# A change to a kernel

A Trainium2 kernel in Tile for eight cores. Each change is traced through the code before it is run; then its result is given, and at the end why.

## The inputs

From the reference program:

~~~python
D_MODEL = 1024
BATCH = 1
SEQ = 2048
DEPTH = 2
CTX_LEN = 256
GRID_W = 64
Q_BLOCK = 128
ROPE_THETA = 10000.0
EPS = 1e-6
MLA_HEADS = 6
MLA_Q_RANK = 256
MLA_KV_RANK = 128
MLA_NOPE = 64
MLA_ROPE = 32
MLA_V = 64
MLA_WIDTH = MLA_HEADS * MLA_V
GQA_HEADS = 6
GQA_KV_HEADS = 2
GQA_HEAD_DIM = 64
GQA_WIDTH = GQA_HEADS * GQA_HEAD_DIM
CONV_CH = 256
CONV_K = 31
MIX_WIDTH = MLA_WIDTH + GQA_WIDTH + CONV_CH
L_MLA_KV = 0
L_MLA_KR = L_MLA_KV + MLA_KV_RANK
L_GQA_K = L_MLA_KR + MLA_ROPE
L_GQA_V = L_GQA_K + GQA_KV_HEADS * GQA_HEAD_DIM
KV_COLS = L_GQA_V + GQA_KV_HEADS * GQA_HEAD_DIM
OFF_MLA_Q = 0
OFF_KV = OFF_MLA_Q + MLA_Q_RANK
OFF_GQA_Q = OFF_KV + KV_COLS
OFF_CONV = OFF_GQA_Q + GQA_WIDTH
OFF_GATE = OFF_CONV + 2 * CONV_CH
IN_COLS = OFF_GATE + MIX_WIDTH
kernel_name = "hybrid_mla_gqa_conformer_dit"
_drawn_inputs = setup_float32
def setup_float32(seed: int = 0) -> dict:
    key = jax.random.key(0)
    ks = jax.random.split(key, 24)
    f32 = jnp.float32
    nrm = lambda k, shape, s: jax.random.normal(k, shape, f32) * s
    L, D = DEPTH, D_MODEL
    return {
        'x': nrm(ks[0], (BATCH, SEQ, D), 1.0),
        'c': nrm(ks[1], (BATCH, D), 1.0),
        'ctx': nrm(ks[2], (BATCH, CTX_LEN, D), 1.0),
        'c_ctx': nrm(ks[3], (D,), 1.0),
        'norm_w': 1.0 + nrm(ks[4], (L, D), 0.05),
        'w_mod': nrm(ks[5], (L, D, 3 * D), 0.5 * D ** -0.5),
        'b_mod': nrm(ks[6], (L, 3 * D), 0.02),
        'w_in': nrm(ks[7], (L, D, IN_COLS), D ** -0.5),
        'mla_q_norm': 1.0 + nrm(ks[8], (L, MLA_Q_RANK), 0.05),
        'mla_w_uq': nrm(ks[9], (L, MLA_Q_RANK, MLA_HEADS * (MLA_NOPE + MLA_ROPE)), MLA_Q_RANK ** -0.5),
        'mla_kv_norm': 1.0 + nrm(ks[10], (L, MLA_KV_RANK), 0.05),
        'mla_w_ukv': nrm(ks[11], (L, MLA_KV_RANK, MLA_HEADS * (MLA_NOPE + MLA_V)), MLA_KV_RANK ** -0.5),
        'gqa_q_norm': 1.0 + nrm(ks[12], (L, GQA_HEAD_DIM), 0.05),
        'gqa_k_norm': 1.0 + nrm(ks[13], (L, GQA_HEAD_DIM), 0.05),
        'conv_dw_w': nrm(ks[14], (L, CONV_K, CONV_CH), CONV_K ** -0.5),
        'conv_dw_b': nrm(ks[15], (L, CONV_CH), 0.02),
        'conv_ln_w': 1.0 + nrm(ks[16], (L, CONV_CH), 0.05),
        'conv_ln_b': nrm(ks[17], (L, CONV_CH), 0.02),
        'conv_pw_w': nrm(ks[18], (L, CONV_CH, CONV_CH), CONV_CH ** -0.5),
        'conv_pw_b': nrm(ks[19], (L, CONV_CH), 0.02),
        'w_out': nrm(ks[20], (L, MIX_WIDTH, D), MIX_WIDTH ** -0.5),
        'final_norm_w': 1.0 + nrm(ks[21], (D,), 0.05),
    }
def setup_float32(seed=0):
    import zlib
    import numpy as np
    out = dict(_drawn_inputs(seed))
    spreads = {}
    factors = {'ctx': 8.0,
     'c_ctx': 7.48,
     'norm_w': 8.0,
     'b_mod': 6.087,
     'mla_q_norm': 8.0,
     'mla_w_uq': 4.122,
     'mla_kv_norm': 8.0,
     'gqa_q_norm': 8.0,
     'gqa_k_norm': 8.0,
     'conv_dw_b': 8.0,
     'conv_ln_w': 8.0,
     'conv_ln_b': 8.0,
     'conv_pw_b': 8.0}
    for name, (base, spread) in spreads.items():
        noise = np.random.default_rng([zlib.crc32(name.encode()), seed]).standard_normal(out[name].shape)
        drawn = base * np.exp(spread * noise) if base else spread * noise
        out[name] = __import__('jax').numpy.asarray(drawn.astype(out[name].dtype))
    for name, factor in factors.items():
        out[name] = (out[name] * factor).astype(out[name].dtype)
    return out
def setup_inputs():
    return {k: jnp.asarray(v).astype(jnp.bfloat16) for k, v in setup_float32(0).items()}
~~~

## The kernel

This version passes the check below. Parts that the changes do not touch are left out, as marked.

~~~python
import numpy as np
import concourse.bass as bass
from concourse import mybir
from concourse.masks import make_identity
F32, F16, BF16 = mybir.dt.float32, mybir.dt.float16, mybir.dt.bfloat16
AF, ALU, AX = mybir.ActivationFunctionType, mybir.AluOpType, mybir.AxisListType
ALL = ("core_a", "core_b", "hbm")
GROUPS = [list(range(8))]
EPS = 1e-6
KONE = 64.0
def input_shard_spec():
    return {
# ... lines 13 to 35 left out
TILES = [(0, 128), (128, 128), (256, 32)]
def kernel(tc, ins, outs):
    nc = tc.nc
    out = outs[0]
    V, S, P, T, SY = nc.vector, nc.scalar, nc.gpsimd, nc.tensor, nc.sync
    pid = nc.partition_id()
    from contextlib import ExitStack
    es = ExitStack()
    with es:
        cst = es.enter_context(tc.sbuf_pool(name="cst", bufs=1))
        wp = es.enter_context(tc.sbuf_pool(name="wp", bufs=1))
        st = es.enter_context(tc.sbuf_pool(name="st", bufs=2))
        kp = es.enter_context(tc.sbuf_pool(name="kp", bufs=2))
        dr = es.enter_context(tc.tile_pool(name="dr", bufs=1, space=bass.MemoryType.DRAM))
        pp = es.enter_context(tc.psum_pool(name="pp", bufs=2))
        cnt = [0]
        def ps_mm(dtype=F32, free=512):
            cnt[0] += 1
            return pp.tile([128, free], dtype, name=f"mm{cnt[0]}", tag="mm", bufs=4)
        def ps_big():
            cnt[0] += 1
            return pp.tile([128, 1024], F32, name=f"big{cnt[0]}", tag="big")
        def ps_o(dtype=F32, free=512):
            cnt[0] += 1
            return pp.tile([128, free], dtype, name=f"po{cnt[0]}", tag="mm", bufs=4)
# ... lines 61 to 73 stand in the diff
                slot, size, bufs = SLOT[tag]
                es_ = mybir.dt.size(dtype)
                free = int(np.prod(shape[1:]))
                t = st.tile([128, size // es_], dtype, name=f"{tag}{cnt[0]}", tag=slot, bufs=bufs)
                v = t[0:shape[0], 0:free]
                if len(shape) == 3:
                    v = v.rearrange("p (a b) -> p a b", b=shape[2])
                return v
            return st.tile(shape, dtype, name=f"{tag}{cnt[0]}", tag=tag, bufs=bufs)
        id32 = cst.tile([128, 128], F32, name="id32")
        id16 = cst.tile([128, 128], F16, name="id16")
        idb = cst.tile([128, 128], BF16, name="idb")
        make_identity(nc, id32[:])
        V.tensor_copy(id16[:], id32[:])
        V.tensor_copy(idb[:], id32[:])
        mhalf = cst.tile([128, 16], F32, name="mhalf")
        V.memset(mhalf[:], -0.5)
        vec = cst.tile([102, 128], BF16, name="vec")
        row = {}
        at = 0
        for nm, n in (("c", 8), ("c_ctx", 8), ("norm_w", 16), ("b_mod", 48), ("mla_q_norm", 4),
                      ("mla_kv_norm", 2), ("conv_dw_b", 4), ("conv_ln_w", 4), ("conv_ln_b", 4), ("conv_pw_b", 4)):
            ap = ins[nm]
            flat = ap[:] if len(ap.shape) == 1 else ap[:, :].flatten()
            S.dma_start(out=vec[at:at + n, :], in_=flat.rearrange("(r p) -> r p", p=128))
            row[nm] = at
            at += n
        dww = cst.tile([124, 128], BF16, name="dww")
        S.dma_start(out=dww[:], in_=ins["conv_dw_w"][:, :, :].flatten().rearrange("(r p) -> r p", p=128))
        wmt = wp.tile([128, 8, 1024], BF16, name="wmt", tag="w_out", bufs=1)
        wm = [wmt[:].rearrange("p a b -> p (a b)")[:, l * 3072:(l + 1) * 3072].rearrange("p (k n) -> p k n", k=8) for l in range(2)]
        for l in range(2):
            SY.dma_start(out=wm[l], in_=ins["w_mod"][l, :, :].rearrange("(k p) n -> p k n", p=128))
        x = [cst.tile([n, 1024], F32, name=f"x{i}") for i, (o, n) in enumerate(TILES)]
        xb = [stile([n, 1024], BF16, f"xb{i}", bufs=1) for i, (o, n) in enumerate(TILES)]
        SY.dma_start(out=xb[0][:], in_=ins["x"][0, 0:128, :])
        SY.dma_start(out=xb[1][:], in_=ins["x"][0, 128:256, :])
        SY.dma_start(out=xb[2][:], in_=ins["ctx"][0, :, :])
        WG = ((256, 672), (1056, 1184, 1312, 1440), (1184, 1312, 1440, 1568), (0, 256), (672, 1056),
              (1568, 1952), (1952, 2336), (2336, 2592))
        def load_weights(l):
            src = ins["w_in"][l, :, :].rearrange("(k p) n -> p k n", p=128)
            wmap = {}
# ... lines 117 to 123 stand in the diff
                        wmap[a, b] = (w, at_ - a)
                        at_ += b - a
            def get(k, a, b):
                for (x0, x1), (w, sh) in wmap.items():
# ... lines 128 to 139 stand in the diff
        def load_wout(l):
            wo = wp.tile([128, 8, 1024], BF16, name=f"wo{l}", tag="w_out", bufs=1)
            SY.dma_start(out=wo[:], in_=ins["w_out"][l, :, :].rearrange("(k p) n -> p k n", p=128))
            return wo
        wts = load_weights(0)
        rope = cst.tile([128, 3, 192], F32, name="rope")
        rtab = nc.inline_tensor(_rope_tables(), name="rope_tab")
        P.dma_start(out=rope[:], in_=rtab[bass.ds(pid * 3, 3), :, :].rearrange("t p f -> p t f"))
# ... lines 148 to 155 stand in the diff
        pv = ps_mm(BF16, 1024)
        T.transpose(pv[:, 0:102], vec[:], idb[0:102, 0:102])
        V.tensor_copy(VT[:], pv[:, 0:102])
        DWT = cst.tile([128, 2, 31, 2], F32, name="DWT")
        pv = ps_mm(BF16, 1024)
        T.transpose(pv[:, 0:124], dww[:], idb[0:124, 0:124])
        V.tensor_scalar(DWT[:].rearrange("p l t c -> p (l t c)"), pv[:, 0:124], 0.5, None, op0=ALU.mult)
        cc = VT[:, 0:16]
        th = cst.tile([128, 16], F32, name="cth")
        S.activation(th[:], cc, AF.Tanh, scale=0.5)
        sc = cst.tile([128, 16], F32, name="csc")
        V.scalar_tensor_tensor(sc[:], th[:], 1.0, cc, op0=ALU.add, op1=ALU.mult)
        V.tensor_scalar(sc[:], sc[:], 0.5, None, op0=ALU.mult)
        s4 = cst.tile([128, 8, 4], F16, name="s4")
        scv = sc[:].rearrange("p (s k) -> p k s", s=2)
        V.tensor_copy(s4[:, :, 0:2], scv)
        V.tensor_tensor(s4[:, :, 2:4], scv, s4[:, :, 0:2], op=ALU.subtract)
        modS = cst.tile([128, 3, 2, 2], F32, name="modS")
        modR = cst.tile([128, 8, 12], F32, name="modR")
        for l in range(2):
            pm = ps_mm()
            for j in range(3):
                for k in range(8):
                    T.matmul(pm[:, j * 4:j * 4 + 4], wm[l][:, k, j * 128:(j + 1) * 128], s4[:, k, :],
# ... lines 180 to 183 left out
            V.tensor_tensor(modS[:, :, l, :], pmv[:, :, 2:4], tmpm[:], op=ALU.add)
        def allgather(dst, src, pattern):
            with tc.collective(replica_groups=GROUPS, shared_outs=[dst], sems=1) as cc_:
                (recv,) = cc_.sems
                inc = cc_.remote_dma_broadcast_einops(dst, src, remote_sem=recv, repeat=pattern)
                cc_.wait_inc(recv, inc, acquire=[dst])
        allgather(modR[:], modS[:].rearrange("p j l s -> p (j l s)"), "R p f -> S p R f")
        MB = cst.tile([128, 24, 2, 2], F32, name="MB")
        modv = modR[:].rearrange("p r (j l s) -> p (r j) l s", j=3, l=2)
        bm = VT[:, row["b_mod"]:row["b_mod"] + 48].rearrange("p (l k) -> p k l", l=2)
        for s in range(2):
            V.tensor_tensor(MB[:, :, :, s], modv[:, :, :, s], bm, op=ALU.add)
        G = cst.tile([128, 2, 2, 8], F32, name="G")
        for l in range(2):
            for s in range(2):
                V.scalar_tensor_tensor(G[:, l, s, :], MB[:, 8:16, l, s], 1.0,
                                       VT[:, row["norm_w"] + 8 * l: row["norm_w"] + 8 * l + 8],
                                       op0=ALU.add, op1=ALU.mult)
        def gate_bcast(l, s):
            gb = stile([128, 1024], F32, f"gb{s}", bufs=1)
            for hh in range(2):
                pg = ps_mm()
                for j in range(4):
                    gc = stile([128, 128], F32, "gcol")
                    V.tensor_copy(gc[:], MB[:, 16 + hh * 4 + j, l, s:s + 1].broadcast_to([128, 128]))
                    T.matmul(pg[:, j * 128:(j + 1) * 128], gc[:], id32[:], start=True, stop=True)
                S.copy(gb[:, hh * 512:(hh + 1) * 512], pg[:])
# ... lines 211 to 217 stand in the diff
        negX = [cst.tile([128, 97], F16, name=f"negX{i}") for i in range(4)]
        for z in negX:
            P.memset(z[:], 0.0)
        nx = [0]
        HR = cst.tile([128, 10, 120], F16, name="HR")
        P.memset(HR[:], 0.0)
        def layer(l, wts):
            w, uq, ukv, pw = wts
            last = l == 1
# ... lines 227 to 256 stand in the diff
                gw = gqw[:, j, l, :]
                for i in range(3):
                    V.scalar_tensor_tensor(tab[:, i, 0, :], rope[:, i, 64:128], f, gw, op0=ALU.mult, op1=ALU.mult)
                    sv = rope[:, i, 128:192].rearrange("p (a h f) -> p a h f", a=2, h=2)
                    gv = gw.rearrange("p (a h f) -> p a h f", a=2, h=2)
                    ov = tab[:, i, 1, :].rearrange("p (a h f) -> p a h f", a=2, h=2)
                    for q in range(2):
                        V.scalar_tensor_tensor(ov[:, :, q, :], sv[:, :, q, :], f, gv[:, :, 1 - q, :],
                                               op0=ALU.mult, op1=ALU.mult)
            def do_rope(src, n, nh, d, ct, stb, tag):
                A = stile([128, 6, 64], F32, "ropeA")
                B = stile([128, 6, 64], F32, "ropeB")
# ... lines 269 to 279 stand in the diff
                for k in range(8):
# ... lines 281 to 356 stand in the diff
            VX = cst.tile([128, 8, 1040], F16, name=f"VX{l}", tag="VX")
            VC = cst.tile([128, 1040], F16, name=f"VC{l}", tag="VC")
            for q in range(parts):
                allgather(KD[q][:, :, :], KS[q][:].rearrange("p h t -> p (h t)"), "R p f -> S p R f")
            allgather(VX[:], VS[:].rearrange("p a h d -> p (a h d)"), "R p f -> S p R f")
            allgather(VC[:], VCS[:].rearrange("p a h d -> p (a h d)"), "R p f -> S (R p) f")
            ntok = 256 if last else 288
            YC = stile([128, 2, 348], F16, "YC", bufs=1)
            if not last:
                P.memset(YC[:], 0.0)
            HB = stile([128, 2, 4, 15], F16, "HB", bufs=1)
            if last:
                P.memset(HB[:], 0.0)
            def chmajor(ps, a):
# ... lines 371 to 377 stand in the diff
                S.activation(th[:, 0:ntok], pg[:, 0:ntok], AF.Tanh, scale=0.5)
                V.scalar_tensor_tensor(YC[:, c, 15:271], th[:, 0:256], 1.0, pa[:, 0:256], op0=ALU.add, op1=ALU.mult)
                if not last:
                    V.scalar_tensor_tensor(YC[:, c, 301:333], th[:, 256:288], 1.0, pa[:, 256:288], op0=ALU.add, op1=ALU.mult)
            P.tensor_copy(HB[:, :, 0, :], YC[:, :, 15:30])
            P.tensor_copy(HB[:, :, 1, :], YC[:, :, 256:271])
            if not last:
                P.tensor_copy(HB[:, :, 2, :], YC[:, :, 301:316])
                P.tensor_copy(HB[:, :, 3, :], YC[:, :, 318:333])
# ... lines 387 to 434 stand in the diff
            nwts = None if last else load_weights(1)
            CV = stile([128, 2, 318], F32, "CV", bufs=1)
            for c in range(2):
                V.tensor_copy(YC[:, c, 0:15], HR[:, bass.ds(pid, 1), c * 60 + 15:c * 60 + 30].rearrange("p a t -> p (a t)"))
                V.tensor_copy(YC[:, c, 271:286], HR[:, bass.ds(pid + 2, 1), c * 60:c * 60 + 15].rearrange("p a t -> p (a t)"))
                if not last:
                    V.tensor_copy(YC[:, c, 286:301], HR[:, bass.ds(pid, 1), c * 60 + 45:c * 60 + 60].rearrange("p a t -> p (a t)"))
                    V.tensor_copy(YC[:, c, 333:348], HR[:, bass.ds(pid + 2, 1), c * 60 + 30:c * 60 + 45].rearrange("p a t -> p (a t)"))
            wd = 256 if last else 318
            def conv_tap(c, t):
                dst = CV[:, c, 0:wd]
                src = YC[:, c, t:t + wd]
                wt = DWT[:, l, t, c:c + 1]
                if t == 0:
                    bcol = row["conv_dw_b"] + 2 * l + c
                    V.tensor_scalar(dst, src, wt, VT[:, bcol:bcol + 1], op0=ALU.mult, op1=ALU.add)
                else:
                    V.scalar_tensor_tensor(dst, src, wt, dst, op0=ALU.mult, op1=ALU.add)
            taps = [(c, t) for c in range(2) for t in range(31)]
            yT = gT
            def conv_rest():
                cT = stile([128, 2, 288], F16, "cT", bufs=1)
                for i, (o, n) in enumerate(TILES[0:2] if last else TILES):
                    co = o if i < 2 else 286
                    pt = ps_mm()
                    for c in range(2):
                        T.transpose(pt[0:n, c * 128:(c + 1) * 128], CV[:, c, co:co + n], id32[:])
# ... lines 462 to 465 left out
                    rs = rstd_of(mv[0:n, 1:2], n, 1, 1.0)
                    z = stile([128, 256], F32, "z")
                    V.tensor_scalar(z[0:n], pt[0:n, 0:256], mv[0:n, 0:1], rs, op0=ALU.subtract, op1=ALU.mult)
                    pt2 = ps_mm()
                    for c in range(2):
                        T.transpose(pt2[:, c * 128:c * 128 + n], z[0:n, c * 128:(c + 1) * 128], id32[0:n, 0:n])
                    for c in range(2):
                        zz = stile([128, 128], F32, "zz")
                        lw, lb = row["conv_ln_w"] + 2 * l + c, row["conv_ln_b"] + 2 * l + c
                        V.tensor_scalar(zz[:, 0:n], pt2[:, c * 128:c * 128 + n], VT[:, lw:lw + 1], VT[:, lb:lb + 1],
                                        op0=ALU.mult, op1=ALU.add)
                        th = stile([128, 288], F32, "th")
                        S.activation(th[:, 0:n], zz[:, 0:n], AF.Tanh, scale=0.5)
                        V.scalar_tensor_tensor(cT[:, c, o:o + n], th[:, 0:n], 1.0, zz[:, 0:n], op0=ALU.add, op1=ALU.mult)
                hb = stile([128, 2], F32, "hb")
                V.tensor_scalar(hb[:], VT[:, row["conv_pw_b"] + 2 * l:row["conv_pw_b"] + 2 * l + 2], 0.5, None, op0=ALU.mult)
                for m in range(2):
                    pc = ps_mm()
                    for c in range(2):
                        T.matmul(pc[:, 0:ntok], pw[:, c, m * 128:(m + 1) * 128], cT[:, c, 0:ntok], start=(c == 0), stop=(c == 1))
                    tmp = stile([128, 288], F32, "th")
                    S.activation(tmp[:, 0:ntok], pc[:, 0:ntok], AF.Identity, bias=hb[:, m:m + 1], scale=0.25)
                    V.tensor_tensor(yT[:, 6 + m, 0:ntok], tmp[:, 0:ntok], gT[:, 6 + m, 0:ntok], op=ALU.mult)
            KT, KC = {}, {}
            def load_k(kh):
# ... lines 491 to 502 stand in the diff
            O = {}
            def new_o():
                for i, (o, n) in enumerate(TILES):
                    O[i] = stile([n, 2, 64], F16, f"O{i}")
            def finish_pair(j):
                for i, (o, n) in enumerate(TILES[0:2] if last else TILES):
                    pt = ps_o(F16, 1024)
                    T.transpose(pt[:, 0:n], O[i][:].rearrange("p h d -> p (h d)"), id16[0:n, 0:n])
                    V.tensor_tensor(yT[:, j, o:o + n], pt[:, 0:n], gT[:, j, o:o + n], op=ALU.mult)
            def kvh(h):
                return h if h < 6 else 6 + (h - 6) // 3
            def neg_row(h, mx, n, o, width):
                z = negX[nx[0] % 4]
                nx[0] += 1
                m1 = stile([128, 1], F32, "m1", bufs=4)
                V.tensor_reduce(m1[0:n], mx, axis=AX.X, op=ALU.max, negate=True)
# ... lines 519 to 537 stand in the diff
                kt = KT[kh][a_]
                if c < 16:
                    return kt[0:rows, c // 2, (c % 2) * 128:(c % 2) * 128 + 128]
                a = c - 16
                return KC[kh, a_][0:rows, a, :, :].rearrange("p r t -> p (r t)")
            def vchunk(c, kh):
                if c < 16:
                    b = (c % 2) * 520 + kh * 65
                    return VX[:, c // 2, b:b + 65]
                b = (c - 16) * 520 + kh * 65
                return VC[:, b:b + 65]
# ... lines 549 to 555 stand in the diff
                kt = KT[kvh(h)]
                pts = []
                for g in range(0, 18, 4):
                    m = min(4, 18 - g)
                    ps = ps_big()
                    for c in range(m):
                        st_mm(ps[:, c * 256:(c + 1) * 256], kt, g + c, h, 0, 256)
                    if g % 8 == 0:
                        pt = stile([128, 8, 256], BF16, "pt")
                        pts.append(pt)
                    S.activation(pt[:, g % 8:g % 8 + m, :].rearrange("p a b -> p (a b)"), ps[:, 0:m * 256], AF.Exp)
                po = ps_o()
                for c in range(18):
                    for t in range(2):
                        T.matmul(po[:, t * 65:(t + 1) * 65], pts[c // 8][:, c % 8, t * 128:(t + 1) * 128],
                                 vchunk(c, kvh(h)), start=(c == 0 and t == 0), stop=(c == 17 and t == 1),
                                 skip_group_check=True)
                rz = stile([128, 2], F32, "rz")
                V.reciprocal(rz[:], po[:, 0:130].rearrange("p (t d) -> p t d", t=2)[:, :, 64])
                for t in range(2):
                    V.tensor_scalar(O[t][:, h % 2, :], po[:, t * 65:t * 65 + 64], rz[:, t:t + 1], 0.5, op0=ALU.mult, op1=ALU.mult)
# ... lines 577 to 583 stand in the diff
                    st_mm(ps[:, a * 32:(a + 1) * 32], kt, 16 + a, h, 256, 32)
                pt = stile([128, 64], BF16, "ptc")
                S.activation(pt[:], ps[:, 0:64], AF.Exp)
                po = ps_o()
                for a in range(2):
                    T.matmul(po[0:32, 0:65], pt[:, a * 32:(a + 1) * 32], vchunk(16 + a, kvh(h)), start=(a == 0), stop=(a == 1))
                rz = stile([128, 2], F32, "rz")
                V.reciprocal(rz[0:32, 0:1], po[0:32, 64:65])
                V.tensor_scalar(O[2][:, h % 2, :], po[0:32, 0:64], rz[0:32, 0:1], 0.5, op0=ALU.mult, op1=ALU.mult)
            order = list(range(12))
# ... lines 594 to 596 left out
            for idx, h in enumerate(order):
# ... lines 598 to 604 left out
                if not last:
# ... lines 606 to 612 left out
            for i, (o, n) in enumerate(TILES[0:2] if last else TILES):
                if i != 1:
                    gb = gate_bcast(l, 0 if i < 2 else 1)
                for a in (0, 512):
                    ps = ps_mm()
                    for k in range(8):
                        T.matmul(ps[0:n, :], yT[:, k, o:o + n], wo[:, k, a:a + 512], start=(k == 0), stop=(k == 7))
                    tmp = stile([128, 512], F32, "otmp")
                    V.tensor_tensor(tmp[0:n], ps[0:n, :], gb[0:n, a:a + 512], op=ALU.mult)
                    P.tensor_tensor(x[i][:, a:a + 512], x[i][:, a:a + 512], tmp[0:n], op=ALU.add)
# ... lines 623 to 632 stand in the diff
        od = dr.tile([8, 128, 2048], BF16, name="od")
        allgather(od[:, :, :], ob[:].rearrange("p i f -> p (i f)"), "R p f -> S R p f")
        for r in range(8):
            SY.dma_start(out=out[0, r * 256:(r + 1) * 256, :].rearrange("(i p) f -> p i f", p=128),
                         in_=od[r, :, :].rearrange("p (i f) -> p i f", i=2))
~~~

## The check

Each version is built for the chip and then run in the instruction-level simulator with its race detector on. The run must end, and the outputs must be finite and agree with the reference within bounds. A version can fail by a data race, a semaphore race, a deadlock, NaN or inf, wrong values, a read of memory that it has not written, or a refusal by the build. The simulator fills memory that was never written with NaN and refuses most reads of bytes that still belong to an earlier tile. Tile gives a tile its slot at its first write; tiles of one tag take their slots in the order in which the code first writes them, while other ready work may be reordered; a deadlock over slots is found when the kernel is built. The race detector takes semaphore waits and drains, with what follows from them, as order. Queue order serves between TensorE's matmuls and transposes, except in the row-tile case below; on another engine it does not order a compute instruction's write after an earlier compute instruction's read, whatever the distance. It also counts as data races, when nothing orders them, two engines on one PSUM bank and 32-partition quadrant, reads included; two matmuls from different row tiles of one tiling mode into one bank and quadrant; and two Pool instructions in which different Q7 cores both read or both write the same 16 partitions, the cores being counted from each operand's start partition. A wait on an engine's compute instruction covers its earlier compute instructions. Most reads of SBUF or PSUM bytes last written under another tensor's name are refused, padding included.

## Change 1, to the kernel above

~~~diff
--- before.py
+++ after.py
@@ -61,13 +61,14 @@
         SLOT = {}
         for nm in ("xhat", "xb0", "xb1", "xb2", "gb0", "gb1", "ob"):
             SLOT[nm] = ("big4", 4096, 3)
-        for nm in ("kv", "sq", "qb", "sqq", "q32", "ropeA", "ropeB", "gq", "gk", "h32", "otmp", "cx", "c32", "z"):
-            SLOT[nm] = ("mid", 2560, 5)
+        for nm in ("kv", "sq", "qb", "sqq", "q32", "ropeA", "ropeB", "gq", "gk", "h32", "otmp", "cx", "c32", "z", "junk"):
+            SLOT[nm] = ("mid", 2560, 8)
         for nm in ("th", "zz"):
-            SLOT[nm] = ("sm", 1152, 3)
+            SLOT[nm] = ("sm", 1280, 4)
         for nm in ("h0", "h1", "KS0", "KS1", "pt"):
             SLOT[nm] = ("A", 4608, 5)
-        SLOT["stg0"] = SLOT["stg1"] = ("stg", 3072, 2)
+        SLOT["stg0"] = SLOT["stg1"] = ("stg", 1536, 6)
+        SLOT["fw"] = ("big4", 4096, 3)
         def stile(shape, dtype, tag, bufs=None):
             cnt[0] += 1
             if tag in SLOT:
@@ -117,7 +118,7 @@
             def load_in(gs):
                 for gi in gs:
                     g = WG[gi]
-                    w = wp.tile([128, 8, 416], BF16, name=f"w{l}_{gi}", tag="w_in", bufs=4)
+                    w = wp.tile([128, 8, 416], BF16, name=f"w{l}_{gi}", tag="w_in", bufs=3)
                     at_ = 0
                     for a, b in zip(g[::2], g[1::2]):
                         SY.dma_start(out=w[:, :, at_:at_ + b - a], in_=src[:, :, a:b])
@@ -128,12 +129,12 @@
                     if x0 <= a and b <= x1:
                         return w[:, k, a + sh:b + sh]
                 assert 0, (a, b)
-            load_in((0, 1, 2, 3))
+            load_in((0, 1, 2))
             uq = wp.tile([128, 2, 576], BF16, name=f"uq{l}", tag="uq", bufs=1)
             SY.dma_start(out=uq[:], in_=ins["mla_w_uq"][l, :, :].rearrange("(k p) n -> p k n", p=128))
             ukv = wp.tile([128, 768], BF16, name=f"ukv{l}", tag="ukv", bufs=1)
             SY.dma_start(out=ukv[:], in_=ins["mla_w_ukv"][l, :, :])
-            load_in((4, 5, 6, 7))
+            load_in((3, 4, 5, 6, 7))
             pw = wp.tile([128, 2, 256], BF16, name=f"pw{l}", tag="pw", bufs=2)
             SY.dma_start(out=pw[:], in_=ins["conv_pw_w"][l, :, :].rearrange("(k p) n -> p k n", p=128))
             return get, uq, ukv, pw
@@ -148,8 +149,6 @@
         gqw = cst.tile([128, 2, 2, 64], BF16, name="gqw")
         for j, nm in enumerate(("gqa_q_norm", "gqa_k_norm")):
             P.dma_start(out=gqw[:, j, :, :], in_=ins[nm][:, :].partition_broadcast(128))
-        fw = cst.tile([128, 1024], BF16, name="fw")
-        P.dma_start(out=fw[:], in_=ins["final_norm_w"][:].partition_broadcast(128))
         for i, (o, n) in enumerate(TILES):
             V.tensor_copy(x[i][:], xb[i][:])
         VT = cst.tile([128, 102], F32, name="VT")
@@ -211,7 +210,7 @@
             return gb
         def rstd_of(ss, n, w, scale):
             ms = stile([128, 8], F32, "ms")
-            rs = stile([128, 8], F32, "rs")
+            rs = stile([128, 8], F32, "rs", bufs=6)
             P.tensor_scalar(ms[0:n, 0:w], ss, scale, EPS, op0=ALU.mult, op1=ALU.add)
             P.tensor_tensor(rs[0:n, 0:w], ms[0:n, 0:w], mhalf[0:n, 0:w], op=ALU.pow)
             return rs[0:n, 0:w]
@@ -227,30 +226,32 @@
             hilo = l == 0
             parts = 2 if hilo else 1
             hh = [stile([128, 8, 288], F16, f"h{i}", bufs=1) for i in range(parts)]
+            xhs = []
             for i, (o, n) in enumerate(TILES):
-                s = 0 if i < 2 else 1
-                junk = stile([128, 1024], F32, "xhat")
-                ss = stile([128, 1], F32, "ss")
+                junk = stile([128, 1024], BF16, "junk", bufs=1)
+                ss = stile([128, 1], F32, "ss", bufs=3)
                 S.activation(junk[0:n, :], x[i][:], AF.Square, accum_out=ss[0:n, :])
                 rs = rstd_of(ss[0:n, :], n, 1, 1.0 / 1024)
                 xh = stile([128, 1024], F32, "xhat")
                 V.tensor_scalar(xh[0:n, :], x[i][:], rs, None, op0=ALU.mult)
-                for g in range(2):
-                    pt = ps_mm()
-                    for j in range(4):
-                        k = g * 4 + j
-                        T.transpose(pt[:, j * n:(j + 1) * n], xh[0:n, k * 128:(k + 1) * 128], id32[0:n, 0:n])
-                    h32 = stile([128, 4, 128], F32, "h32")
-                    for j in range(4):
-                        k = g * 4 + j
-                        S.activation(hh[0][:, k, o:o + n], pt[:, j * n:(j + 1) * n], AF.Identity,
+                xhs.append(xh)
+            for k in range(8):
+                pt = ps_mm()
+                for i, (o, n) in enumerate(TILES):
+                    T.transpose(pt[:, o:o + n], xhs[i][0:n, k * 128:(k + 1) * 128], id32[0:n, 0:n])
+                for s, o, n in ((0, 0, 256), (1, 256, 32)):
+                    if hilo or k % 2 == 0:
+                        S.activation(hh[0][:, k, o:o + n], pt[:, o:o + n], AF.Identity,
                                      bias=MB[:, k, l, s:s + 1], scale=G[:, l, s, k:k + 1])
-                        if hilo:
-                            V.tensor_scalar(h32[:, j, 0:n], pt[:, j * n:(j + 1) * n], G[:, l, s, k:k + 1],
-                                            MB[:, k, l, s:s + 1], op0=ALU.mult, op1=ALU.add)
-                    if hilo:
-                        V.tensor_tensor(hh[1][:, g * 4:g * 4 + 4, o:o + n], h32[:, :, 0:n],
-                                        hh[0][:, g * 4:g * 4 + 4, o:o + n], op=ALU.subtract)
+                    else:
+                        V.tensor_scalar(hh[0][:, k, o:o + n], pt[:, o:o + n], G[:, l, s, k:k + 1],
+                                        MB[:, k, l, s:s + 1], op0=ALU.mult, op1=ALU.add)
+                if hilo:
+                    h32 = stile([128, 288], F32, "h32")
+                    for s, o, n in ((0, 0, 256), (1, 256, 32)):
+                        V.tensor_scalar(h32[:, o:o + n], pt[:, o:o + n], G[:, l, s, k:k + 1],
+                                        MB[:, k, l, s:s + 1], op0=ALU.mult, op1=ALU.add)
+                    (P if k % 4 == 3 else V).tensor_tensor(hh[1][:, k, :], h32[:], hh[0][:, k, :], op=ALU.subtract)
             Cq = stile([128, 3, 2, 64], F32, "Cq", bufs=1)
             Ck = stile([128, 3, 2, 64], F32, "Ck", bufs=1)
             for tab, j, f in ((Cq, 0, 0.125), (Ck, 1, 1.0)):
@@ -269,11 +270,13 @@
                 Av, Bv = A[0:n, 0:nh, 0:d], B[0:n, 0:nh, 0:d]
                 ctb = ct.unsqueeze(1).broadcast_to([n, nh, d])
                 V.tensor_tensor(Av, src, ctb, op=ALU.mult)
-                for a in range(2):
-                    for q in range(2):
-                        lo, lo2 = a * d // 2 + q * d // 4, a * d // 2 + (1 - q) * d // 4
-                        V.tensor_tensor(Bv[:, :, lo:lo + d // 4], src[:, :, lo2:lo2 + d // 4],
-                                        stb[:, lo:lo + d // 4].unsqueeze(1).broadcast_to([n, nh, d // 4]), op=ALU.mult)
+                f = d // 4
+                sv = src.rearrange("p h (a q f) -> p h a q f", a=2, q=2)
+                bv = B[0:n, 0:nh, 0:d].rearrange("p h (a q f) -> p h a q f", a=2, q=2)
+                tv = stb.rearrange("p (a q f) -> p a q f", a=2, q=2)
+                for q in range(2):
+                    V.tensor_tensor(bv[:, :, :, q, :], sv[:, :, :, 1 - q, :],
+                                    tv[:, :, q, :].unsqueeze(1).broadcast_to([n, nh, 2, f]), op=ALU.mult)
                 V.tensor_tensor(Av, Av, Bv, op=ALU.add)
                 return Av
             def inproj(ps, o, n, a, b, k_parts):
@@ -281,76 +284,100 @@
                     for q in range(k_parts):
                         T.matmul(ps, hh[q][:, k, o:o + n], w(k, a, b), start=(k == 0 and q == 0),
                                  stop=(k == 7 and q == k_parts - 1))
-            def normT(src_ps, n, nk, rs, gname, grow, o, gscale):
+            def normT(src, n, nk, rs, grow, gscale, res):
                 xh = stile([128, 256], F32, "cx")
-                V.tensor_scalar(xh[0:n, 0:nk * 128], src_ps, rs, None, op0=ALU.mult)
+                V.tensor_scalar(xh[0:n, 0:nk * 128], src, rs, None, op0=ALU.mult)
+                yield
                 pt = ps_mm()
                 for j in range(nk):
                     T.transpose(pt[:, j * n:(j + 1) * n], xh[0:n, j * 128:(j + 1) * 128], id32[0:n, 0:n])
+                yield
                 c32 = stile([128, 2, 128], F32, "c32")
-                chi = stile([128, 2, 128], F16, "chi")
-                clo = stile([128, 2, 128], F16, "clo")
+                chi = stile([128, 2, 128], F16, "chi", bufs=3)
+                clo = stile([128, 2, 128], F16, "clo", bufs=3) if hilo else None
                 for j in range(nk):
                     gcol = VT[:, grow + j:grow + j + 1]
                     V.tensor_scalar(c32[:, j, 0:n], pt[:, j * n:(j + 1) * n], gcol, gscale, op0=ALU.mult, op1=ALU.mult)
                 S.copy(chi[:, 0:nk, 0:n], c32[:, 0:nk, 0:n])
                 if hilo:
                     V.tensor_tensor(clo[:, 0:nk, 0:n], c32[:, 0:nk, 0:n], chi[:, 0:nk, 0:n], op=ALU.subtract)
-                return [chi, clo][0:parts]
-            def split(dst, src, sl, bcast=None):
+                res.extend([chi, clo][0:parts])
+                yield
+            def split(dst, src, sl):
                 S.copy(dst[0][sl], src)
                 if hilo:
                     V.tensor_tensor(dst[1][sl], src, dst[0][sl], op=ALU.subtract)
-            def heads_T(stg, dst, n, o, nh):
+            def heads_T(stg, dst, n, o, h0, nh, rows):
                 for q in range(parts):
-                    for h0 in range(0, nh, 6 if nh == 12 else 8):
-                        m = min(6 if nh == 12 else 8, nh - h0)
-                        pt = ps_o(F16, 1024)
-                        for h in range(m):
-                            T.transpose(pt[0:97, h * n:(h + 1) * n], stg[q][0:n, h0 + h, 0:97], id16[0:n, 0:n])
-                        S.copy(dst[q][0:97, h0:h0 + m, o:o + n],
-                               pt[0:97, 0:m * n].rearrange("p (h n) -> p h n", h=m))
+                    r = rows[q]
+                    pt = ps_mm(F16, 1024)
+                    for h in range(nh):
+                        T.transpose(pt[0:r, h * n:(h + 1) * n], stg[q][0:n, h, 0:r], id16[0:n, 0:n])
+                    (S.copy if q == 0 else V.tensor_copy)(dst[q][0:r, h0:h0 + nh, o:o + n],
+                                                          pt[0:r, 0:nh * n].rearrange("p (h n) -> p h n", h=nh))
+            def interleave(gens):
+                gens = list(gens)
+                while gens:
+                    for g in list(gens):
+                        try:
+                            next(g)
+                        except StopIteration:
+                            gens.remove(g)
             KS = [stile([97, 8, 288], F16, f"KS{i}", bufs=1) for i in range(parts)]
             VS = stile([128, 2, 8, 65], F16, "VS", bufs=1)
             VCt = stile([32, 8, 65], F16, "VCt", bufs=1)
             VCS = stile([16, 2, 8, 65], F16, "VCS", bufs=1)
-            for i, (o, n) in enumerate(TILES):
+            P.memset(VS[:, :, :, 64:65], 1.0)
+            P.memset(VCt[:, :, 64:65], 1.0)
+            def kv_chain(i):
+                o, n = TILES[i]
                 ps = ps_mm()
                 inproj(ps[0:n, 0:416], o, n, 256, 672, parts)
                 kv = stile([128, 416], F32, "kv")
                 S.copy(kv[0:n, :], ps[0:n, 0:416])
+                yield
                 sq = stile([128, 416], F32, "sq")
-                ss = stile([128, 8], F32, "kss")
+                ss = stile([128, 8], F32, "kss", bufs=3)
                 V.tensor_tensor(sq[0:n, 0:288], kv[0:n, 0:288], kv[0:n, 0:288], op=ALU.mult)
                 V.tensor_reduce(ss[0:n, 0:1], sq[0:n, 0:128], axis=AX.X, op=ALU.add)
                 V.tensor_reduce(ss[0:n, 1:3], sq[0:n, 160:288].rearrange("p (g d) -> p g d", g=2), axis=AX.X, op=ALU.add)
                 V.tensor_scalar(ss[0:n, 1:3], ss[0:n, 1:3], 2.0, None, op0=ALU.mult)
                 rs = rstd_of(ss[0:n, 0:3], n, 3, 1.0 / 128)
-                ct = normT(kv[0:n, 0:128], n, 1, rs[:, 0:1], "mla_kv_norm", row["mla_kv_norm"] + l, o, 1.0)
-                pk = ps_big()
-                for a in (0, 512):
+                yield
+                ct = []
+                yield from normT(kv[0:n, 0:128], n, 1, rs[:, 0:1], row["mla_kv_norm"] + l, 1.0, ct)
+                pks = []
+                for g in range(2):
+                    pk = ps_mm()
                     for q in range(parts):
-                        b = min(768, a + 512)
-                        T.matmul(pk[0:n, a:b], ct[q][:, 0, 0:n], ukv[:, a:b], start=(q == 0), stop=(q == parts - 1))
-                stg = [stile([128, 12, 128], F16, f"stg{q}") for q in range(parts)]
-                P.memset(stg[0][0:n, 0:8, 64:97], 0.0)
-                P.memset(stg[0][0:n, 0:8, 96:97], KONE)
-                if hilo:
-                    P.memset(stg[1][0:n, 0:8, 64:97], 0.0)
-                pkv = pk[0:n, 0:768].rearrange("p (h d) -> p h d", h=6)
-                split(stg, pkv[:, :, 0:64], (slice(0, n), slice(0, 6), slice(0, 64)))
+                        T.matmul(pk[0:n, 0:384], ct[q][:, 0, 0:n], ukv[:, g * 384:(g + 1) * 384], start=(q == 0), stop=(q == parts - 1))
+                    pks.append(pk[0:n, 0:384].rearrange("p (h d) -> p h d", h=3))
                 vdst = VS[:, i, :, :] if i < 2 else VCt[:]
-                S.copy(vdst[:, 0:6, 0:64], pkv[:, :, 64:128])
+                stg = [stile([128, 6, 128], F16, f"stg{q}") for q in range(parts)]
+                P.memset(stg[0][0:n, :, 96:97], KONE)
+                for g in range(2):
+                    split(stg, pks[g][:, :, 0:64], (slice(0, n), slice(g * 3, g * 3 + 3), slice(0, 64)))
+                    S.copy(vdst[:, g * 3:g * 3 + 3, 0:64], pks[g][:, :, 64:128])
                 P.tensor_copy(vdst[:, 6:8, 0:64], kv[0:n, 288:416].rearrange("p (g d) -> p g d", g=2))
-                P.memset(vdst[:, :, 64:65], 1.0)
                 kr = do_rope(kv[0:n, 128:160].unsqueeze(1), n, 1, 32, rope[0:n, i, 0:32], rope[0:n, i, 32:64], "kr")
                 split(stg, kr.broadcast_to([n, 6, 32]), (slice(0, n), slice(0, 6), slice(64, 96)))
+                yield
+                heads_T(stg, KS, n, o, 0, 6, (97, 96))
+                yield
+                stg = [stile([128, 6, 128], F16, f"stg{q}") for q in range(parts)]
+                P.memset(stg[0][0:n, 0:2, 64:96], 0.0)
+                P.memset(stg[0][0:n, 0:2, 96:97], KONE)
                 gk = stile([128, 2, 64], F32, "gk")
                 V.tensor_tensor(gk[0:n], kv[0:n, 160:288].rearrange("p (g d) -> p g d", g=2),
                                 rs[:, 1:3].unsqueeze(2).broadcast_to([n, 2, 64]), op=ALU.mult)
                 gr = do_rope(gk[0:n], n, 2, 64, Ck[0:n, i, 0, :], Ck[0:n, i, 1, :], "gk")
-                split(stg, gr, (slice(0, n), slice(6, 8), slice(0, 64)))
-                heads_T(stg, KS, n, o, 8)
+                split(stg, gr, (slice(0, n), slice(0, 2), slice(0, 64)))
+                yield
+                heads_T(stg, KS, n, o, 6, 2, (97, 64))
+            if hilo:
+                P.memset(KS[1][64:97, 6:8, :], 0.0)
+                P.memset(KS[1][96:97, :, :], 0.0)
+            interleave(kv_chain(i) for i in range(3))
             SY.dma_start(out=VCS[:, 0, :, :], in_=VCt[0:16])
             SY.dma_start(out=VCS[:, 1, :, :], in_=VCt[16:32])
             KD = [dr.tile([97, 8, 8 * 288], F16, name=f"KD{l}_{q}") for q in range(parts)]
@@ -371,7 +398,8 @@
                 for k in range(8):
                     T.matmul(ps, w(k, a, a + 128), hh[0][:, k, 0:ntok], start=(k == 0), stop=(k == 7))
             for c in range(2):
-                pa, pg = ps_mm(), ps_mm()
+                pb = ps_big()
+                pa, pg = pb[:, 0:512], pb[:, 512:1024]
                 chmajor(pg[:, 0:ntok], 1312 + c * 128)
                 chmajor(pa[:, 0:ntok], 1056 + c * 128)
                 th = stile([128, 288], F32, "th")
@@ -387,48 +415,60 @@
             allgather(HR[:, 1:9, :], HB[:].rearrange("p c s t -> p (c s t)"), "R p f -> S p R f")
             gT = stile([128, 8, 288], F16, "gT", bufs=1)
             def gates(j):
-                pg = ps_mm()
+                pg = ps_big()
                 chmajor(pg[:, 0:ntok], 1568 + j * 128)
                 th = stile([128, 288], F32, "th")
                 S.activation(th[:, 0:ntok], pg[:, 0:ntok], AF.Tanh, scale=0.5)
                 V.scalar_tensor_tensor(gT[:, j, 0:ntok], th[:, 0:ntok], 1.0, pg[:, 0:ntok], op0=ALU.add, op1=ALU.mult)
-            QS = [stile([97, 12, 288], F16, f"QS{i}", bufs=1) for i in range(parts)]
-            for i, (o, n) in enumerate(TILES[0:2] if last else TILES):
-                ps = ps_big()
-                inproj(ps[0:n, 0:256], o, n, 0, 256, parts)
-                inproj(ps[0:n, 512:896], o, n, 672, 1056, parts)
+            QS = [stile([128, 12, 288], F16, f"QS{i}", bufs=1) for i in range(parts)]
+            def q_chain(i):
+                o, n = TILES[i]
                 qb = stile([128, 640], F32, "qb")
-                S.copy(qb[0:n, 0:256], ps[0:n, 0:256])
-                S.copy(qb[0:n, 256:640], ps[0:n, 512:896])
+                for a, b, w0 in ((0, 256, 0), (256, 640, 416)):
+                    ps = ps_mm()
+                    inproj(ps[0:n, 0:b - a], o, n, a + w0, b + w0, parts)
+                    S.copy(qb[0:n, a:b], ps[0:n, 0:b - a])
+                yield
                 sq = stile([128, 640], F32, "sqq", bufs=1)
-                ss = stile([128, 8], F32, "kss")
+                ss = stile([128, 8], F32, "kss", bufs=3)
                 V.tensor_tensor(sq[0:n, :], qb[0:n, :], qb[0:n, :], op=ALU.mult)
                 V.tensor_reduce(ss[0:n, 0:1], sq[0:n, 0:256], axis=AX.X, op=ALU.add)
                 V.tensor_reduce(ss[0:n, 1:7], sq[0:n, 256:640].rearrange("p (g d) -> p g d", g=6), axis=AX.X, op=ALU.add)
                 V.tensor_scalar(ss[0:n, 1:7], ss[0:n, 1:7], 4.0, None, op0=ALU.mult)
                 rs = rstd_of(ss[0:n, 0:7], n, 7, 1.0 / 256)
-                ct = normT(qb[0:n, 0:256], n, 2, rs[:, 0:1], "mla_q_norm", row["mla_q_norm"] + 2 * l, o, 96.0 ** -0.5)
-                pq = ps_big()
+                yield
+                ct = []
+                yield from normT(qb[0:n, 0:256], n, 2, rs[:, 0:1], row["mla_q_norm"] + 2 * l, 96.0 ** -0.5, ct)
+                q32 = stile([128, 6, 96], F32, "q32")
                 for g in range(2):
+                    pq = ps_mm()
                     for k in range(2):
                         for q in range(parts):
-                            T.matmul(pq[0:n, g * 512:g * 512 + 288], ct[q][:, k, 0:n], uq[:, k, g * 288:(g + 1) * 288],
+                            T.matmul(pq[0:n, 0:288], ct[q][:, k, 0:n], uq[:, k, g * 288:(g + 1) * 288],
                                      start=(k == 0 and q == 0), stop=(k == 1 and q == parts - 1))
-                q32 = stile([128, 6, 96], F32, "q32")
-                for g in range(2):
-                    S.copy(q32[0:n, g * 3:g * 3 + 3, :], pq[0:n, g * 512:g * 512 + 288].rearrange("p (h d) -> p h d", h=3))
-                stg = [stile([128, 12, 128], F16, f"stg{q}") for q in range(parts)]
-                for q in range(parts):
-                    P.memset(stg[q][0:n, :, 64:97], 0.0)
+                    S.copy(q32[0:n, g * 3:g * 3 + 3, :], pq[0:n, 0:288].rearrange("p (h d) -> p h d", h=3))
+                yield
+                stg = [stile([128, 6, 128], F16, f"stg{q}") for q in range(parts)]
                 split(stg, q32[0:n, :, 0:64], (slice(0, n), slice(0, 6), slice(0, 64)))
                 qr = do_rope(q32[0:n, :, 64:96], n, 6, 32, rope[0:n, i, 0:32], rope[0:n, i, 32:64], "qr")
                 split(stg, qr, (slice(0, n), slice(0, 6), slice(64, 96)))
+                yield
+                heads_T(stg, QS, n, o, 0, 6, (96, 96))
+                yield
+                stg = [stile([128, 6, 128], F16, f"stg{q}") for q in range(parts)]
+                P.memset(stg[parts - 1][0:n, :, 64:96], 0.0)
                 gq = stile([128, 6, 64], F32, "gq")
                 V.tensor_tensor(gq[0:n], qb[0:n, 256:640].rearrange("p (g d) -> p g d", g=6),
                                 rs[:, 1:7].unsqueeze(2).broadcast_to([n, 6, 64]), op=ALU.mult)
                 gr = do_rope(gq[0:n], n, 6, 64, Cq[0:n, i, 0, :], Cq[0:n, i, 1, :], "gq")
-                split(stg, gr, (slice(0, n), slice(6, 12), slice(0, 64)))
-                heads_T(stg, QS, n, o, 12)
+                split(stg, gr, (slice(0, n), slice(0, 6), slice(0, 64)))
+                if hilo:
+                    S.copy(stg[0][0:n, :, 64:128], gr)
+                yield
+                heads_T(stg, QS, n, o, 6, 6, (128, 96) if hilo else (96,))
+            if hilo:
+                P.memset(QS[1][96:97, 0:6, :], 0.0)
+            interleave(q_chain(i) for i in range(2 if last else 3))
             for j in range(8):
                 gates(j)
             wo = load_wout(l)
@@ -491,12 +531,20 @@
                 if kh in KT or kh > 7:
                     return
                 r = []
+                gqa2 = hilo and kh >= 6
                 for q in range(parts):
                     cnt[0] += 1
-                    kt = kp.tile([97, 8, 288], F16, name=f"kt{cnt[0]}", tag=f"kt{q}", bufs=2)
-                    SY.dma_start(out=kt[:], in_=KD[q][:, :, kh * 288:(kh + 1) * 288])
-                    kc = kp.tile([97, 2, 8, 16], F16, name=f"kc{cnt[0]}", tag=f"kc{q}", bufs=2)
-                    P.tensor_copy(kc[:], kt[:, :, 256:288].rearrange("p r (a t) -> p a r t", a=2))
+                    kt = kp.tile([128, 8, 288], F16, name=f"kt{cnt[0]}", tag=f"kt{q}", bufs=2)
+                    cols = slice(kh * 288, (kh + 1) * 288)
+                    if gqa2 and q == 1:
+                        rows = 128
+                        SY.dma_start(out=kt[0:64], in_=KD[0][0:64, :, cols])
+                        SY.dma_start(out=kt[64:128], in_=KD[1][0:64, :, cols])
+                    else:
+                        rows = 97 if q == 0 else 96
+                        SY.dma_start(out=kt[0:rows], in_=KD[q][0:rows, :, cols])
+                    kc = kp.tile([128, 2, 8, 16], F16, name=f"kc{cnt[0]}", tag=f"kc{q}", bufs=2)
+                    P.tensor_copy(kc[0:rows], kt[0:rows, :, 256:288].rearrange("p r (a t) -> p a r t", a=2))
                     r.append(kt)
                     KC[kh, q] = kc
                 KT[kh] = r
@@ -519,19 +567,20 @@
                 V.tensor_scalar(z[0:n, 96:97], m1[0:n], 1.0 / KONE, None, op0=ALU.mult)
                 pr = ps_mm()
                 T.matmul(pr[0:97, 0:n], z[0:n, :], id16[0:n, 0:n], start=True, stop=True)
-                V.tensor_copy(QS[0][96:97, h, o:o + n], pr[96:97, 0:n])
+                V.tensor_copy(QS[1 if hilo and h >= 6 else 0][96:97, h, o:o + n], pr[96:97, 0:n])
             def s_pass(h):
                 kt = KT[kvh(h)][0]
+                kr_ = 96 if h < 6 else 64
                 for t in range(2):
                     mx = stile([128, 5], F32, "mx", bufs=4)
-                    q = QS[0][0:96, h, t * 128:(t + 1) * 128]
+                    q = QS[0][0:kr_, h, t * 128:(t + 1) * 128]
                     for p in range(5):
                         ps = ps_mm()
                         if p < 4:
-                            T.matmul(ps[:, :], q, kt[0:96, 2 * p:2 * p + 2, 0:256], start=True, stop=True)
+                            T.matmul(ps[:, :], q, kt[0:kr_, 2 * p:2 * p + 2, 0:256], start=True, stop=True)
                             V.tensor_reduce(mx[:, p:p + 1], ps[:, :], axis=AX.X, op=ALU.max)
                         else:
-                            T.matmul(ps[:, 0:256], q, kt[0:96, :, 256:288], start=True, stop=True)
+                            T.matmul(ps[:, 0:256], q, kt[0:kr_, :, 256:288], start=True, stop=True)
                             V.tensor_reduce(mx[:, p:p + 1], ps[:, 0:256], axis=AX.X, op=ALU.max)
                     neg_row(h, mx[:], 128, t * 128, 5)
             def kchunk(kh, a_, rows, c):
@@ -549,7 +598,7 @@
             def st_mm(ps, kt, c, h, o, n):
                 prods = [(0, 0, 97)]
                 if hilo:
-                    prods += [(0, 1, 97), (1, 0, 96)]
+                    prods = [(0, 1, 96), (1, 0, 96), (0, 0, 97)] if h < 6 else [(1, 0, 128), (0, 1, 97)]
                 for i, (a, b, rows) in enumerate(prods):
                     T.matmul(ps, kchunk(kvh(h), a, rows, c), QS[b][0:rows, h, o:o + n], start=(i == 0), stop=(i == len(prods) - 1))
             def attn(h):
@@ -577,7 +626,8 @@
             def ctx_attn(h):
                 kt = KT[kvh(h)]
                 ps = ps_mm()
-                T.matmul(ps[0:32, 0:256], QS[0][0:96, h, 256:288], kt[0][0:96, :, 256:288], start=True, stop=True)
+                kr_ = 96 if h < 6 else 64
+                T.matmul(ps[0:32, 0:256], QS[0][0:kr_, h, 256:288], kt[0][0:kr_, :, 256:288], start=True, stop=True)
                 neg_row(h, ps[0:32, 0:256], 32, 256, 256)
                 ps = ps_mm()
                 for a in range(2):
@@ -623,10 +673,12 @@
             return nwts
         nw = layer(0, wts)
         layer(1, nw)
+        fw = stile([128, 1024], BF16, "fw")
+        P.dma_start(out=fw[:], in_=ins["final_norm_w"][:].partition_broadcast(128))
         ob = stile([128, 2, 1024], BF16, "ob")
         for i in range(2):
             junk = stile([128, 1024], F32, "xhat")
-            ss = stile([128, 1], F32, "ss")
+            ss = stile([128, 1], F32, "ss", bufs=3)
             S.activation(junk[:], x[i][:], AF.Square, accum_out=ss[:])
             rs = rstd_of(ss[:], 128, 1, 1.0 / 1024)
             V.scalar_tensor_tensor(ob[:, i, :], x[i][:], rs, fw[:], op0=ALU.mult, op1=ALU.mult)
~~~

### Trace

1. Hunks in order.
- SLOT: `mid` 5→8 buffers, `sm` 3×1152→4×1280, `stg` 2×3072→6×1536, `fw` joins `big4`, and `junk` joins `mid`.
- `w_in` 4→3 buffers; group 3 moves behind `ukv`. The constant `fw` is removed.
- `rs` gets 6 buffers.
- Norm: three `xhat` tiles are held and `pt` is filled per k. Odd k goes to V in layer 1, and `hh[1]` is on P for k=3,7.
- `do_rope`: two 4-D multiplies instead of four.
- `normT`, `kv_chain` and `q_chain` become interleaved generators. New Pool memsets touch `VS`, `VCt`, `KS[1][64:97, 6:8]`, `KS[1][96:97]` and `QS[1][96:97, 0:6]`.
- Conv and gates use `ps_big`. `load_k` packs 128 rows for GQA. `neg_row`, `s_pass`, `st_mm` and `ctx_attn` follow that layout.
- The tail loads `fw` late; `ss` has 3 buffers.

2. Can `w_in` with three slots deadlock? Groups 0, 1, 2 take the slots. Group 3 waits for group 0 (kv columns 256:672, last read by `kv_chain`), 4 for 1 and 5 for 2 (conv), 6 for 3 and 7 for 4 (both `q_chain`). kv, conv, q and gates come in that order in the code, and none needs a later group. In layer 1, groups 0 to 2 wait for layer 0's 5 to 7, whose last readers are the gates, before `load_weights(1)`. No cycle.

3. Do the held tiles fit? `xhs` holds 3 `xhat` in the 3 slots of `big4`; `xb0..2` were released by the copies to `x`, and `gb0`/`gb1` end with layer 0. Tail: `fw`, `junk`, `ob` make 3, and the second `junk` waits for the first. In `q_chain`, `mid` peaks at rope: 3 `qb` + 3 `q32` + `ropeA` + `ropeB` = 8 of 8. Chain 0 then frees `q32`, A and B before chain 1 asks. `cx` ×3 and one `c32` with 3 `qb` make 7. `stg` holds 3 chains × 2 = 6, freed by `heads_T`. `rs` holds 3 of 6, `chi` 3 of 3.

4. PSUM: `mm` has four one-bank slots. `normT` holds three `pt` across a yield; all are read before the first `pk`. Two `big` tiles add four banks: eight in all. `pt[:, o:o + n]` ends at column 288. Its 32-row transpose starts at row 0 like the 128-row ones, and a transpose overwrites, so cleared bits cost nothing.

5. Space. In bytes with 32-byte padding: `cst` about 40,800; `wp` 16384+19968+2304+1536+2048 = 42,240; `kp` 18432+2048 = 20,480. In `st` the shared slots are 12288+20480+5120+23040+9216 = 70,144, and the rest about 39,008 (`QS` 13824, `gT` 4608, `Cq`/`Ck` 3072, `chi`/`clo` 3072 and so on). The sum is near 212,672. The Trainium skill's SBUF page gives about 208 KiB usable, 212,992. It fits only narrowly; small tiles in left-out lines leave that uncertain.

6. Values, layer 0. For h<6 the products are `(0, 1, 96), (1, 0, 96), (0, 0, 97)`: row 96 is KONE times the `neg_row` value, added once. For h≥6, `(1, 0, 128)` multiplies key hi over lo by query hi twice (`S.copy(stg[0][0:n, :, 64:128], gr)`). `(0, 1, 97)` multiplies key hi, zeros and KONE by query lo, zeros and the `neg_row` value. That gives hi·hi + lo·hi + hi·lo + row. Layer 1 uses only `(0, 0, 97)`, with rows 64:96 zeroed through `stg[parts - 1]`. The sums are right.

7. Written before read? `KS[1]` heads 0:6: rows 0:96 by `heads_T`, row 96 by memset. Heads 6:8: rows 0:64 by `heads_T`, rows 64:97 by memset. So the gather reads nothing unwritten. `kt` and `kc` are read only in the rows loaded: 97, 96 or 128. `QS[1]` row 96 for h≥6 comes from `neg_row`, columns 256:288 in `ctx_attn`.

8. Operand rules. The rope operands `[n, nh, 2, f]` have three free dims, as many as the DVE page gives each operand of `s3s3d3_tt`. In the `hh[1]` subtraction P reads only `h32` and `hh`, both SBUF. The memset start partitions are 64 (33 rows) and 96 (1 row).

9. New Pool neighbours. The code issues, in order:
`P.memset(VS[:, :, :, 64:65], 1.0)`, start 0, 128 partitions;
`P.memset(VCt[:, :, 64:65], 1.0)`, start 0, 32 partitions;
`P.memset(KS[1][64:97, 6:8, :], 0.0)`, start 64;
`P.memset(KS[1][96:97, :, :], 0.0)`, start 96.
Are the Q7 cores the same for the same partitions? Counted from the start partition, in the `VS` memset core 4 writes 64–79 and core 6 writes 96–111. In the first `KS[1]` memset core 0 writes 64–79, core 1 80–95 and core 2 partition 96. In the second, core 0 writes partition 96. Different cores therefore write the same 16 partitions, which the check counts as a data race unless a wait orders them.

10. Does something order them? `KS[1]` takes an `A` slot: `h0`, `h1` and the two `KS` tiles use four of five, none used before. So in layer 0 its memset has no release to wait for. `VS` and `KS[1]` are different tensors, so no data dependency links them. The GPSIMD page states that consecutive Pool instructions are no barrier between cores: core k begins N+1 when its own share of N is done. The overlap of the two `KS[1]` memsets at partition 96, heads 6:8, could give Tile a dependency; that does not cover the `VS` pair.

11. Could reordering hide it? If the `KS[1]` memset moves earlier, its neighbours are other full-width start-0 writes, such as `P.memset(HR[:], 0.0)` or the `hh[1]` subtraction for k=3,7. If later, they are the `rstd_of` writes, whose wait is on V, and that V work does not wait for the `KS[1]` memset. `P.memset(QS[1][96:97, 0:6, :], 0.0)` repeats the pattern with core 0 on 96–111. In the printed code before the change, the Pool compute operands start at partition 0.

12. Forecast. Arithmetic, slots and initialisation hold. Space is tight and would be refused first if the unseen small tiles exceed the margin, which looks unlikely. The fault met is the start-64 and start-96 Pool memsets beside start-0 ones with no wait between them. The doubt is whether the generated semaphores happen to separate them, since no printed line shows one. A data race is forecast.

Verdict before the run: it fails with a data race (chance of passing: 42 in 100).

### Result

The version passed the check.

## Why change 1 passed

A near version deadlocked:

~~~text
concourse.bass_interp.DeadlockException: Deadlock detected!
Tile VS786_3824 (needed by I-3827, InstMemset from kernel.py::330) is waiting for a slot of tag 'VS' of pool 'st' (bufs=1); all of that tag's slots are held by VS47_414.
Tile VCt787_3825 (needed by I-3828, InstMemset from kernel.py::331) is waiting for a slot of tag 'VCt' of pool 'st' (bufs=1); all of that tag's slots are held by VCt48_415.
Tile Cq783_3803 (needed by I-3805, InstTensorScalarPtr from kernel.py::260) is waiting for a slot of tag 'Cq' of pool 'st' (bufs=1); all of that tag's slots are held by Cq43_392.
[cut]
~~~

From that version to this one:

~~~diff
--- before.py
+++ after.py
@@ -211,5 +211,5 @@
         def rstd_of(ss, n, w, scale):
             ms = stile([128, 8], F32, "ms")
-            rs = stile([128, 8], F32, "rs")
+            rs = stile([128, 8], F32, "rs", bufs=6)
             P.tensor_scalar(ms[0:n, 0:w], ss, scale, EPS, op0=ALU.mult, op1=ALU.add)
             P.tensor_tensor(rs[0:n, 0:w], ms[0:n, 0:w], mhalf[0:n, 0:w], op=ALU.pow)
~~~

The most fragile place is the lifetime of `rs` across the interleaved chains. `interleave` makes all three `kv_chain` generators call `rstd_of` in their second round. `rs[:, 1:3]` is read for the last time by the `gk` multiply, in the eighth. So three `rs` tiles live at once, as they do in layer 0's `q_chain` until `gq`.

The near version gave no `bufs`, so pool `st` supplied 2. Chain 2's `rs` then waits for chain 0's, which is released only after `gk`. But `cx` and `gk` share the tag `mid`, and tiles of one tag are first written in code order: chain 2's `cx`, which reads the missing `rs`, precedes chain 0's `gk`. That closes the cycle.

The printed message names `VS`, `VCt` and `Cq` waiting for tiles such as `VS47_414`, which the stalled earlier layer most likely still holds. No `rs` line is printed, but the `rs` line is the only one that differs. `rs = stile([128, 8], F32, "rs", bufs=6)` leaves room for three. In the kernel before the change, the code wrote each tile's whole chain before the next tile's, so 2 sufficed.

The rule, first writes in code order within one tag, is stated with the check; the printed lines of the message show only waits for slots. The near version yields no program for a chip.

The trace in hindsight. Step 9's race is conditional on no wait, and step 10 rightly finds no direct data dependency between `VS` and `KS[1]`. Steps 11 and 12 went wrong, and step 12 draws the false conclusion: "beside start-0 ones with no wait between them". Adjacency in the source was taken for adjacency without order, though step 12 itself admitted doubt. Step 11 said the V work does not wait for the `KS[1]` memset; yet `V.tensor_scalar(xh[0:n, 0:nk * 128], src, rs, None, op0=ALU.mult)` waits on Pool's `rs`, and such a wait covers Pool's earlier compute instructions, the memset among them if it is scheduled before that `rs`. A later Pool instruction that waits on this V work inherits that order. The run reported no race; which wait separated the `VS` and `KS[1]` memsets is not printed. The core arithmetic in step 9 stands, and the pass settles nothing about the chip there.

Step 3 counted correctly, "`rs` holds 3 of 6", but never asked what fewer would do, nor set `cx` before `gk` in `mid`. The refusal for space that steps 5 and 12 left open did not occur.

To carry over. When serial per-tile work becomes interleaved generators, count for each tag how many tiles stay live between first write and last read across the yields, and check whether that last reader needs a slot queued behind the waiting chain.
